# A change to a kernel

A Trainium2 kernel in raw Bass. Each change is traced through the code before it is run; then its result is given, and at the end why.

## The inputs

From the reference program:

~~~python
D_MODEL = 2048
BATCH = 1
SEQ = 128
DEPTH = 2
DEC_BATCH = 1
DEC_SEQ = 128
PAST_LEN = 128
GRID_W = 64
HEAD_DIM = 64
BLK = 128
A_HEADS = 8
A_KV_HEADS = 2
A_GROUP = A_HEADS // A_KV_HEADS
WIN = 128
DIFF_HEADS = 4
DIFF_V_DIM = 2 * HEAD_DIM
NA_HEADS = 8
NA_ROWS = 8
NA_COLS = 16
F_GROUPS = 4
F_GROUP_W = 128
N_BRANCH = 4
BR_W = A_HEADS * HEAD_DIM
IN_W = A_HEADS * HEAD_DIM + 2 * A_KV_HEADS * HEAD_DIM + 2 * DIFF_HEADS * 2 * HEAD_DIM + DIFF_HEADS * DIFF_V_DIM + 3 * NA_HEADS * HEAD_DIM + F_GROUPS * F_GROUP_W
N_GROUPS = 4
EXP_PER_GROUP = 4
N_EXPERTS = N_GROUPS * EXP_PER_GROUP
TOP_K = 2
D_EXPERT = 256
ROPE_BASE = 10000.0
EPS = 1e-6
NEG = -1e30
kernel_name = 'hybrid_diffusion_prefix_trunk_step'
F32 = jnp.float32
_drawn_inputs = setup_inputs
def setup_inputs(seed: int = 0) -> dict:
    key = jax.random.key(seed)
    ks = iter(jax.random.split(key, 40))
    def nrm(shape, scale=1.0):
        return jax.random.normal(next(ks), shape, F32) * scale
    D = D_MODEL
    return {
        'x_prompt': nrm((BATCH, SEQ, D)),
        'x_sample': nrm((DEC_BATCH, DEC_SEQ, D)),
        'cache_attn_k': nrm((DEC_BATCH, DEPTH, PAST_LEN, A_KV_HEADS, HEAD_DIM)),
        'cache_attn_v': nrm((DEC_BATCH, DEPTH, PAST_LEN, A_KV_HEADS, HEAD_DIM)),
        'cache_diff_k': nrm((DEC_BATCH, DEPTH, PAST_LEN, DIFF_HEADS, 2, HEAD_DIM)),
        'cache_diff_v': nrm((DEC_BATCH, DEPTH, PAST_LEN, DIFF_HEADS, DIFF_V_DIM)),
        'cache_na_k': nrm((DEC_BATCH, DEPTH, PAST_LEN, NA_HEADS, HEAD_DIM)),
        'cache_na_v': nrm((DEC_BATCH, DEPTH, PAST_LEN, NA_HEADS, HEAD_DIM)),
        'c': nrm((DEC_BATCH, D)),
        'c_ctx': nrm((D,)),
        'w_mod': nrm((DEPTH, D, 6 * D), D ** -0.5),
        'b_mod': nrm((DEPTH, 6 * D), 0.01),
        'norm1_g': 1.0 + nrm((DEPTH, D), 0.05),
        'w_in': nrm((DEPTH, D, IN_W), D ** -0.5),
        'attn_sink': nrm((DEPTH, A_HEADS)),
        'diff_lambda': nrm((DEPTH, 4, HEAD_DIM), 0.1),
        'diff_sub_g': 1.0 + nrm((DEPTH, DIFF_V_DIM), 0.05),
        'na_rpb': nrm((DEPTH, NA_HEADS, 2 * NA_ROWS - 1, 2 * NA_COLS - 1), 0.1),
        'w_branch': nrm((DEPTH, N_BRANCH, BR_W, D), BR_W ** -0.5),
        'w_gate': nrm((DEPTH, D, N_BRANCH * D), D ** -0.5),
        'b_gate': nrm((DEPTH, N_BRANCH * D), 0.01),
        'w_out': nrm((DEPTH, D, D), D ** -0.5),
        'norm2_g': 1.0 + nrm((DEPTH, D), 0.05),
        'w_router_group': nrm((DEPTH, D, N_GROUPS), D ** -0.5),
        'b_router_group': nrm((DEPTH, N_GROUPS), 0.01),
        'w_router_expert': nrm((DEPTH, D, N_EXPERTS), D ** -0.5),
        'b_router_expert': nrm((DEPTH, N_EXPERTS), 0.01),
        'w_exp_gate': nrm((DEPTH, N_EXPERTS, D, D_EXPERT), D ** -0.5),
        'w_exp_up': nrm((DEPTH, N_EXPERTS, D, D_EXPERT), D ** -0.5),
        'w_exp_down': nrm((DEPTH, N_EXPERTS, D_EXPERT, D), D_EXPERT ** -0.5),
        'final_g': 1.0 + nrm((D,), 0.05),
    }
def setup_inputs(seed=0):
    import zlib
    import numpy as np
    out = dict(_drawn_inputs(seed))
    spreads = {}
    factors = {'b_gate': 3.48,
     'b_router_group': 3.093,
     'attn_sink': 8.0,
     'na_rpb': 2.879,
     'b_router_expert': 3.01}
    for name, (base, spread) in spreads.items():
        noise = np.random.default_rng([zlib.crc32(name.encode()), seed]).standard_normal(out[name].shape)
        drawn = base * np.exp(spread * noise) if base else spread * noise
        out[name] = __import__('jax').numpy.asarray(drawn.astype(out[name].dtype))
    for name, factor in factors.items():
        out[name] = (out[name] * factor).astype(out[name].dtype)
    return out
~~~

## The kernel

This version passes the check below. Parts that the changes do not touch are left out, as marked.

~~~python
import math
from contextlib import ExitStack
import numpy as np
import concourse.bass as bass
from concourse import mybir
F32 = mybir.dt.float32
F32R = mybir.dt.float32r
U32 = mybir.dt.uint32
I32 = mybir.dt.int32
ALU = mybir.AluOpType
ACT = mybir.ActivationFunctionType
AX = mybir.AxisListType
P = 128
TILES = 2
PROMPT, SAMPLE = 0, 1
COLS = 512
KB = 4
RAW_SLOTS = 4
SPLIT_SLOTS = 2
# ... lines 20 to 23 left out
EPS = 1e-6
# ... lines 25 to 32 left out
        self.at = {}
        self.loop = None
        self.first = False
    def next(self, name):
        k = self.at.get(name, 0)
        self.at[name] = k + 1
        if self.loop is None:
            return k
        register, first, start, rates = self.loop
        return (register - first) * rates.get(name, 0) + k
    def done(self, name):
        k = self.next(name)
        self.at[name] -= 1
        return k
# ... lines 47 to 90 left out
    which = np.tile(np.arange(16, dtype=np.float32), (P, 1))
# ... lines 92 to 97 left out
    places, at = {}, 0
# ... lines 99 to 102 left out
def trunk(nc, io, places, sizes):
    D = io["x_prompt"].shape[2]
    DEPTH = io["attn_sink"].shape[0]
    NK = D // P
    NE, DE, IN_W = sizes
    NCH = D // COLS
    MODS = 6 * D // COLS
    UPC = NK // KB
    FIRST = 2 * D // COLS
    def mod_stage(l, stage):
        spans = {"fourier": [(l, MODS - 4, MODS - 3)], "attention": [(l, MODS - 3, MODS)]}
        if l + 1 < DEPTH:
            spans = {"fourier": [(l, MODS - 4, MODS - 2)], "attention": [(l, MODS - 2, MODS), (l + 1, 0, 4)],
                     "norm": [(l + 1, 4, FIRST)]}
# ... lines 117 to 120 left out
    STORES = 1 + 2 * NCH
    STAGES = ("fourier", "attention", "norm", "turn back")
    MOD_ORDER = [(0, c) for c in range(FIRST)] + [m for l in range(DEPTH) for s in STAGES for m in mod_stage(l, s)]
# ... lines 124 to 129 left out
    DOWN = GROUP_N * NCH
    LAYER_CHUNKS = IN_CHUNKS + 1 + (2 * 4 + NCH) * NCH + NE + DOWN
    ROWS = 2 * KB
    EARLY = range(3, 3 + SPLIT_SLOTS * HALVES)
    W_OUT_SLOTS = {"unit": NCH} | {f"{n}{i}": NCH // RAW_SLOTS for n in ("in", "split") for i in range(RAW_SLOTS)}
    LAM = [0.8 - 0.6 * math.exp(-0.3 * l) for l in range(DEPTH)]
    with ExitStack() as ctx:
        spot = [(nc.sbuf_base + 31) // 32 * 32]
        def place(name, shape, dtype=F32, at=None):
            size = 4 * int(np.prod(shape[1:]))
            where = spot[0] if at is None else at
            t = nc.alloc_sbuf_tensor_at(name, shape, dtype, offset=where)
            if at is None:
                spot[0] += (size + 31) // 32 * 32
            return t
# ... lines 145 to 148 left out
        x = place("x", [P, TILES, D])
# ... lines 150 to 155 left out
        region = spot[0]
# ... lines 157 to 160 left out
        final_gain = place("final_gain", [P, D], at=mix)
        in_mod_w = place("in_mod_w", [P, 2, KB, COLS], at=region)
        in_mod_acc = place("in_mod_acc", [P, DENSE, 2, COLS], at=region + 16384)
        gate_mod_w = [place(f"gate_mod_w{i}", [P, KB, COLS], at=a) for i, a in enumerate((region + 32768, mix + 8192))]
        gate_mod_acc = place("gate_mod_acc", [P, 2, 2, COLS], at=mix)
        spot[0] += 4 * TILES * D
        hid_high = place("hid_high", [P, NE * 2, TILES, P], F32R, at=region)
        hid_low = place("hid_low", [P, NE * 2, TILES, P], F32R, at=region + 4 * NE * 2 * TILES * P)
        gate_row = place("gate_row", [P, TILES, D], at=mix)
        mixer_row = place("mixer_row", [P, TILES, D], at=region + 40960)
        merged_t_high = place("merged_t_high", [P, KB, TILES, P], F32R, at=region + 57344)
        merged_t_low = place("merged_t_low", [P, KB, TILES, P], F32R, at=region + 61440)
        normed = place("normed", [P, TILES, D], at=region + 4 * NE * 4 * TILES * P - 16384)
        router_raw = place("router_raw", [P, NK, 20], at=region + 32768)
        qk_t = place("qk_t", [P, 2, 12, P], at=mix)
        hankel = place("hankel", [P, C_H, P], at=mix + 8 * 12 * P)
        e_buf = place("e_buf", [P, 2, 1024])
        ones_at = spot[0] - 8192
        sig = place("sig", [P, TILES, COLS], at=spot[0] - 8192)
        prod = place("prod", [P, TILES, COLS], at=spot[0] - 4096)
# ... lines 181 to 194 left out
        gains = place("gains", [P, 2 * DEPTH, NK])
        scale_t = place("scale_t", [P, NK, TILES])
        cond = place("cond", [P, NK, 32])
        sub_g = place("sub_g", [P, DEPTH])
        sinks = place("sinks", [P, DEPTH, A_H])
        small = place("small", [P, 128])
        spans = place("spans", [P, 2, NE], I32, at=spot[0] - 256)
        numbers = place("numbers", [P, 3 * P], at=region)
        sort = place("sort", [P, TILES, 2 * P], at=region + 2048)
        ranks = place("ranks", [P, 256], at=region + 4096)
        diag = place("diag", [P, 2, COLS], at=full_at)
        sort_windows = place("sort_windows", [P, TILES, GROUP_N, P], at=region + 12288)
        by_token = place("by_token", [P, TILES, D], at=region + 16384)
        unsort_rest = place("unsort_rest", [P, TILES, P], F32R, at=region + 4 * NE * 4 * TILES * P)
# ... lines 209 to 211 left out
        router_b = place("router_b", [P, DEPTH, 20])
        route = place("route", [P, TILES, 96], at=region + 32768 + 240 * NK)
        ones = place("ones", [P, P], at=region + 66560)
        picked = place("picked", [P, TILES, 8])
# ... lines 216 to 221 stand in the diff
        esum = small[:, 32:40]
        rsum = small[:, 40:48]
        esink = small[:, 48:56]
        unit_cond = small[:, 96:104].rearrange("p (k w) -> p k w", w=2)
        sub_sq, sub_rstd = small[:, 56:60], small[:, 60:64]
# ... lines 227 to 241 left out
        chunk_read, gate_ready = sem("chunk_read"), sem("gate_ready")
# ... lines 243 to 250 left out
        squares, mean_ready, root_ready, normed_ready = sem("squares"), sem("mean_ready"), sem("root_ready"), sem("normed_ready")
# ... lines 252 to 260 left out
        sub_squares, sub_mean, sub_root, sub_ready, sub_turned = sem("sub_squares"), sem("sub_mean"), sem("sub_root"), sem("sub_ready"), sem("sub_turned")
# ... lines 262 to 273 left out
        out_sorted_high, out_back, added = sem("out_sorted_high"), sem("out_back"), sem("added")
# ... lines 275 to 303 left out
        def _(sp):
# ... lines 305 to 324 left out
            sp.dma_start(normed[0:NK, 0, 0:P], io["c_ctx"].rearrange("(k p) -> k p", p=P)).then_inc(start_in, 16)
            sp.dma_start(normed[NK:2 * NK, 0, 0:P], io["c"].rearrange("a (k p) -> (a k) p", p=P)).then_inc(start_in, 16)
            for l in range(DEPTH):
                sp.dma_start(normed[0:MODS * 4, 0, (1 + l) * P:(2 + l) * P],
                             io["b_mod"][l].rearrange("(k p) -> k p", p=P)).then_inc(start_in, 16)
            for l in range(DEPTH):
                for i, n in enumerate(("norm1_g", "norm2_g")):
                    r = (2 * l + i) * NK
                    sp.dma_start(normed[r:r + NK, 0, 3 * P:4 * P],
# ... lines 334 to 340 left out
            for l in range(DEPTH):
# ... lines 342 to 345 left out
            for l in range(DEPTH):
                def operands():
                    if l:
                        sp.wait_ge(added, NCH * l)
# ... lines 350 to 377 left out
                def mixers():
                    beside = mod_stage(l, "fourier") + mod_stage(l, "attention")
                    load_mods(beside[:1])
                    sp.wait_ge(chunk_read, LAYER_CHUNKS * l + IN_CHUNKS + 1)
# ... lines 382 to 395 left out
                def gates(n):
                    for b in range(4):
                        for j in range(UPC):
                            load(unit("w_gate", (n + (l * 4 + b) * NCH) * UPC + j))
# ... lines 400 to 416 left out
                        load(unit("w_branch", n + (l * 4 + b) * NCH))
                        if b == 1 and not at.first:
                            w_out(n - 1)
                def gate_mod(n, e):
                    load_dense([z[:, :, :] for z in gate_mod_w], l * MODS + GATE_MODS + NCH * (e // UPC) + n, e % UPC)
                def w_out(quarter):
                    for m in range(NCH):
                        load(unit("w_out", (m + l * NCH) * UPC + quarter))
                at.rounds(sp, NCH, gates, W_OUT_SLOTS)
                w_out(NCH - 1)
# ... lines 427 to 431 left out
                def routing():
                    sp.dma_start(numbers[:, :], io["numbers"]).then_inc(numbers_in, 16)
                    load_mods(mod_stage(l, "norm") + mod_stage(l, "turn back"))
# ... lines 435 to 444 left out
                def down(n):
                    for j in range(NE * DE // P // KB):
                        load(unit("w_exp_down", (n + l * NCH) * (NE * DE // P // KB) + j))
                at.rounds(sp, NCH, down)
            sp.wait_ge(added, NCH * DEPTH)
            sp.dma_start(final_gain[:, :], io["final_g"].rearrange("(a n) -> a n", a=1).broadcast_to([P, D])).then_inc(final_in, 16)
# ... lines 451 to 454 left out
            sp.wait_ge(cache_stored, 16 * 6 * DEPTH)
        @block.scalar
        def _(act):
            at = Cursor()
            def split_high(width=COLS):
                slot, part = at.parity("unit", RAW_SLOTS), at.parity("unit", SPLIT_SLOTS)
# ... lines 461 to 463 left out
                for h in range(HALVES):
                    need(act, unit_used, (u - SPLIT_SLOTS) * HALVES + h + 1)
                    ks = slice(h * HALF, (h + 1) * HALF)
                    act.activation(high_w[:, part, ks, 0:width], raw_w[:, slot, ks, 0:width], ACT.Copy).then_inc(high_ready, 1)
            def split_early(half):
                if half == 0:
                    act.wait_ge(raw_in[at.parity("unit", RAW_SLOTS)], at.done(f"in{at.parity('unit', RAW_SLOTS)}") * 16 + 16)
                slot, part, u = at.parity("unit", RAW_SLOTS), at.parity("unit", SPLIT_SLOTS), at.done("unit")
                act.wait_ge(unit_used, (u - SPLIT_SLOTS) * HALVES + half + 1)
                ks = slice(half * HALF, (half + 1) * HALF)
                act.activation(high_w[:, part, ks, :], raw_w[:, slot, ks, :], ACT.Copy).then_inc(high_ready, 1)
                if half == HALVES - 1:
                    at.next("unit")
                    at.next(f"in{slot}")
# ... lines 478 to 489 stand in the diff
                    act.wait_ge(norm_full, at.next("norm_group") + 1)
                    act.activation(in_high[:, g * KB:(g + 1) * KB, t, :],
                                   full[:, i % 2, :].rearrange("p (k n) -> p k n", n=P), ACT.Copy).then_inc(norm_high, 1)
# ... lines 493 to 505 stand in the diff
                    act.wait_ge(unit_used, (at.done("unit") - after) * HALVES)
                    for t in range(TILES):
                        dst, src = proj[:, t, bass.ds(col, width)], banks[copy_proj.pair * 2 + t][:, 0:width]
                        if isinstance(col, int) and col == AQ:
# ... lines 510 to 514 left out
                        copied.then_inc(chunk_read, 1)
                at.at["chunk"] = at.at.get("chunk", 0) - 1
                mods_done()
                def w_in_pair(i):
                    for h in range(2):
# ... lines 520 to 524 left out
                        else:
                            at.next("chunk")
# ... lines 527 to 541 left out
                for t in (SAMPLE, PROMPT):
                    n = at.next("fourier")
                    act.wait_ge(f_first, n + 1)
                    for g in range(2):
                        for part, scale in ((0, 1.0 / P), (1, -1.0 / P)):
                            src = banks[g][:, :].rearrange("p (g c n) -> p g c n", g=2, c=2)[:, :, part, :]
                            dst = e_buf[:, t, g * 512:(g + 1) * 512].rearrange("p (g c n) -> p g c n", g=2, c=2)[:, :, part, :]
# ... lines 549 to 564 left out
                def exps(G):
# ... lines 566 to 572 left out
                    for r in range(4):
                        bank, c = score_row(G, r, t)
                        k = 4 * (G % 2) + r
                        done = act.activation(e_buf[:, G % 2, r * w:(r + 1) * w], bank[:, c:c + w], ACT.Exp,
                                              bias=neg_top[:, k:k + 1], accum_out=esum[:, k:k + 1])
# ... lines 578 to 592 left out
                for G, (j, b, t, g) in enumerate(GROUPS):
# ... lines 594 to 600 left out
                    elif g == 1:
                        n = at.next("sub")
                        act.wait_ge(pv_done, NG * l + G + 1)
                        for h in range(B_H):
# ... lines 605 to 612 stand in the diff
                        copy_qk(j + 2)
                def gate_pair(b):
                    return (l * LAYER_CHUNKS + IN_CHUNKS + 1 + 2 * b) % 2
                def sigmoids(b, after, done_s, width=COLS):
                    act.wait_ge(unit_used, (at.done("unit") - after) * HALVES)
                    need(act, chunk_read, at.done("chunk") - 1)
# ... lines 619 to 623 left out
                def gates(n):
                    for b in range(4):
# ... lines 626 to 634 left out
                        at.next("chunk")
                        split_high()
                        sigmoids(gate_pair(b), 1, chunk_read)
                        at.next("chunk")
# ... lines 639 to 651 left out
                def w_out_splits():
                    for m in range(NCH):
                        split_high()
                        at.next("chunk")
                at.rounds(act, NCH, gates, W_OUT_SLOTS | {"chunk": NCH, "merged": TILES})
                split_high()
                split_high()
                merged_copies()
                split_high()
# ... lines 661 to 668 stand in the diff
                    act.activation(by_token[:, i % 2, i // 2 * COLS:(i // 2 + 1) * COLS], banks[i % 2][:, :], ACT.Copy).then_inc(back_copied, 1)
                for i in range(2):
                    copy_back(i)
                act.wait_ge(route_top, 2 * l + 1)
                for t in range(TILES):
                    done = act.activation(route[:, t, 64:68], route[:, t, 0:4], ACT.Exp, bias=route[:, t, 41:42],
                                          accum_out=route[:, t, 42:43])
# ... lines 676 to 680 left out
                mods_done.units += UPC * len(mod_stage(l, "norm") + mod_stage(l, "turn back"))
# ... lines 682 to 698 left out
                def gate_values(pair, after):
                    act.wait_ge(unit_used, (at.done("unit") - after) * HALVES)
                    need(act, chunk_read, at.done("chunk") - 1)
# ... lines 702 to 708 left out
                def window_piece(j, first):
                    at.next("window")
                    if first is not None:
                        act.wait_ge(unit_used, (at.done("unit") - UPC + 1) * HALVES)
                        ks = slice(j * KB, (j + 1) * KB)
                        act.activation(win_high[:, ks, :], by_slot[:, ks, bass.ds(first, P)], ACT.Copy).then_inc(window_high, 1)
                def experts(g):
                    first = None if at.first else act.value_load(spans[0:1, 0, bass.ds(g * PER, 1)], min_val=0, max_val=P)
                    for h in range(PER):
# ... lines 718 to 737 left out
                        at.next("chunk")
# ... lines 739 to 756 left out
                def down_pair(i):
                    for h in range(2):
                        for g in range(GROUP_N):
# ... lines 760 to 763 left out
                            else:
                                at.next("sorted_out")
                            at.next("chunk")
# ... lines 767 to 774 stand in the diff
            def split_low(width=COLS, beside=None):
                slot, part = at.parity("unit", RAW_SLOTS), at.parity("unit", SPLIT_SLOTS)
                u = at.next("unit")
                for h in range(HALVES):
                    dve.wait_ge(high_ready, u * HALVES + h + 1)
                    ks = slice(h * HALF, (h + 1) * HALF)
                    dve.tensor_tensor(low_w[:, part, ks, 0:width], raw_w[:, slot, ks, 0:width],
                                      high_w[:, part, ks, 0:width].bitcast(F32), ALU.subtract).then_inc(low_ready[slot], 1)
# ... lines 783 to 792 left out
            def dense_product(acc, weights, row, fresh):
                if fresh:
                    return dve.tensor_scalar(acc, weights, row, None, ALU.mult)
                return dve.scalar_tensor_tensor(acc, weights, row, acc, ALU.mult, ALU.add)
            def dense_store(layer, c, chunks, sums):
                dve.wait_ge(dense_summed, at.next("dense_store") + 1)
                own = mod[:, layer, bass.ds(4 * c, 4 * chunks), :]
                dve.tensor_tensor(own, own, sums.rearrange("p (k w) -> p k w", w=2), ALU.add).then_inc(dense_stored, 1)
            def split_early(half):
                slot, part, u = at.parity("unit", RAW_SLOTS), at.parity("unit", SPLIT_SLOTS), at.done("unit")
                dve.wait_ge(high_ready, u * HALVES + half + 1)
                ks = slice(half * HALF, (half + 1) * HALF)
                dve.tensor_tensor(low_w[:, part, ks, :], raw_w[:, slot, ks, :], high_w[:, part, ks, :].bitcast(F32),
# ... lines 806 to 813 left out
            def mod_store(layer, c):
# ... lines 815 to 817 left out
                dve.tensor_tensor(own, own, mod_bank[:, 0:8].rearrange("p (k w) -> p k w", w=2), ALU.add).then_inc(mod_stored, 1)
            def mod_step(units):
                for unit in range(max(units, 1)):
                    if at.done("mod_store") < at.done("mod_copy"):
                        mod_store(*MOD_ORDER[at.done("mod_store")])
                    if units:
                        at.at["mod_unit"] = at.done("mod_unit") + 1
                    if at.done("mod_unit") // UPC > at.done("mod_copy"):
# ... lines 826 to 835 stand in the diff
                if l or which:
                    root_mean_square()
                dve.drain()
                dve.scalar_tensor_tensor(scale_t[:, :, :], mod[:, l, scale:scale + NK, :], 1.0,
                                         gains[:, gain, :].unsqueeze(2).broadcast_to([P, NK, 2]), ALU.add, ALU.mult)
                def low(i):
                    t, g = i // KB, i % KB
                    dve.wait_ge(norm_high, at.next("norm_low") + 1)
                    dst = slice(g * KB, (g + 1) * KB)
                    dve.tensor_tensor(in_low[:, dst, t, :], full[:, i % 2, :].rearrange("p (k n) -> p k n", n=P),
                                      in_high[:, dst, t, :].bitcast(F32), ALU.subtract).then_inc(norm_low, 1)
                def scaled(t):
                    dve.tensor_scalar(normed[:, t, :], x[:, t, :], rstd[:, t:t + 1], None, ALU.mult).then_inc(normed_ready, 1)
                scaled(0)
                for i in range(2 * KB):
# ... lines 851 to 854 left out
                    for k in range(KB):
                        kk = g * KB + k
                        dst = by_token_t[:, kk, t, :] if which else full[:, i % 2, k * P:(k + 1) * P]
                        done = dve.tensor_scalar(dst, turn_banks[i % 2][:, k * P:(k + 1) * P],
                                                 scale_t[:, kk, t:t + 1], mod[:, l, shift + kk, t:t + 1], ALU.mult, ALU.add)
# ... lines 860 to 871 left out
            dve.tensor_copy(mod[:, :, :, :].rearrange("p l k w -> p (l k) w"),
                            mod_bank[:, 32:32 + DEPTH * MODS * 4].unsqueeze(2).broadcast_to([P, DEPTH * MODS * 4, 2]))
            dve.tensor_copy(gains[:, :, :].rearrange("p l k -> p (l k)"), mod_bank[:, 224:224 + 4 * NK])
            dve.tensor_tensor(cond[:, :, 0:2].rearrange("p k w -> p w k"),
                              mod_bank[:, 0:2 * NK].rearrange("p (w k) -> p w k", w=2),
                              sig[:, 0, 0:2 * NK].rearrange("p (w k) -> p w k", w=2), ALU.mult).then_inc(cond_ready, 1)
            root_mean_square()
# ... lines 879 to 883 left out
            dve.wait_ge(vectors_in, 16 * 4 * DEPTH)
            for l in range(DEPTH):
                dve.tensor_scalar(sub_g[:, l:l + 1], sub_g[:, l:l + 1], 1.0 - LAM[l], None, ALU.mult)
            for l in range(DEPTH):
                norm(l, 0)
                def w_in_pair(i):
# ... lines 890 to 902 left out
                    at.next("chunk")
                    at.next("chunk")
# ... lines 905 to 907 left out
                at.next("chunk")
                dve.wait_ge(chunk_read, LAYER_CHUNKS * l + IN_CHUNKS + 1)
                cos, sin = (constant("rope")[:, i * 32:(i + 1) * 32].rearrange("p (x f) -> p x f", x=2) for i in range(2))
                for a, n in ((AQ, 10), (BQ, 16)):
# ... lines 912 to 916 left out
                    dve.tensor_tensor(u, one, s, ALU.mult)
                    dve.tensor_tensor(v, two, s, ALU.mult)
                    dve.drain()
                    dve.tensor_tensor(one, one, c, ALU.mult)
                    dve.tensor_tensor(two, two, c, ALU.mult)
                    dve.drain()
                    dve.tensor_tensor(one, one, v, ALU.subtract)
                    dve.tensor_tensor(two, two, u, ALU.add).then_inc(roped, 1)
# ... lines 925 to 927 left out
                dve.tensor_tensor(quad[:, :, 0, :], quad[:, :, 0, :], quad[:, :, 1, :], ALU.mult)
                dve.drain()
                dve.tensor_reduce(lam_sum, quad[:, :, 0, :], AX.X, ALU.add).then_inc(lam_sum_ready, 1)
                dve.wait_ge(hankel_in, 64 * (l + 1))
                dve.tensor_tensor(hankel[:, :, :], hankel[:, :, :], mask.unsqueeze(1).broadcast_to([P, C_H, P]), ALU.add).then_inc(hankel_ready, 1)
                def out_rest(first, step, t, source, scale=None):
                    n = at.next("out")
                    dve.wait_ge(out_high, n + 1)
                    s = slice(first, first + step * (source.shape[1] - 1) + 1, step)
                    if scale is None:
                        done = dve.tensor_tensor(br_low[:, s, t, :], source, br_high[:, s, t, :].bitcast(F32), ALU.subtract)
                    else:
                        done = dve.scalar_tensor_tensor(br_low[:, s, t, :], source, scale, br_high[:, s, t, :].bitcast(F32),
                                                        ALU.mult, ALU.subtract)
# ... lines 942 to 950 left out
                dve.tensor_scalar(lam, lam, LAM[l], None, ALU.add)
                def tops(G):
# ... lines 953 to 965 left out
                    dve.tensor_scalar(neg_top[:, k:k + 4], top[:, k:k + 4], -1.0, None, ALU.mult).then_inc(top_ready, 1)
                def weights(G):
# ... lines 968 to 970 left out
                    if b == "A":
                        dve.tensor_tensor(esum[:, k:k + 4], esum[:, k:k + 4], esink[:, k:k + 4], ALU.add)
                        dve.drain()
                    dve.reciprocal(rsum[:, k:k + 4], esum[:, k:k + 4])
                    dve.drain()
                    e = e_buf[:, G % 2, 0:4 * w].rearrange("p (r n) -> p r n", n=w)
                    if b == "B":
                        odd = rsum[:, k + 1:k + 4:2]
                        dve.tensor_scalar(odd, odd, lam, None, ALU.mult)
                        dve.drain()
                        for h in range(2):
                            dve.tensor_scalar(e[:, 2 * h + 1, :], e[:, 2 * h + 1, :], rsum[:, k + 2 * h + 1:k + 2 * h + 2], None, ALU.mult)
                        dve.drain()
                        for h in range(2):
                            done = dve.scalar_tensor_tensor(e[:, 2 * h, :], e[:, 2 * h, :], rsum[:, k + 2 * h:k + 2 * h + 1],
                                                            e[:, 2 * h + 1, :], ALU.mult, ALU.subtract)
                    else:
                        done = dve.tensor_tensor(e, e, rsum[:, k:k + 4].unsqueeze(2).broadcast_to([P, 4, w]), ALU.mult)
# ... lines 989 to 992 left out
                for G, (j, b, t, g) in enumerate(GROUPS):
# ... lines 994 to 998 left out
                    if b != "B":
                        first, step = (g, 2) if b == "A" else (8 + 2 * g, 1)
                        out_rest(first, step, t, banks[4][:, 0:2 * P].rearrange("p (k n) -> p k n", n=P))
# ... lines 1002 to 1010 stand in the diff
                                          sub_rstd.unsqueeze(2).broadcast_to([P, B_H, P]), ALU.mult).then_inc(sub_ready, 1)
                        out_rest(4, 1, t, banks[4][:, :].rearrange("p (k n) -> p k n", n=P), scale=sub_g[:, l:l + 1])
                    mod_step(0)
                def merge(pair, b, n, after):
                    at.next("chunk")
                    dve.drain()
                    dve.wait_ge(chunk_read, at.next("chunk"))
# ... lines 1018 to 1020 left out
                    cols = bass.ds(n * COLS, COLS)
                    for t in range(TILES):
                        dst = merged[:, t, :] if b == 0 else prod[:, t, :]
                        done = dve.tensor_tensor(dst, banks[2 * pair + t][:, :], sig[:, t, :], ALU.mult)
                    if b:
                        dve.drain()
                        done = dve.tensor_tensor(merged[:, :, :], merged[:, :, :], prod[:, :, :], ALU.add)
                    done.then_inc(chunk_read, 1)
# ... lines 1029 to 1031 left out
                def add_to_x(m, after):
                    at.next("chunk")
# ... lines 1034 to 1036 left out
                    cols = slice(m * COLS, (m + 1) * COLS)
                    for t in range(TILES):
                        dve.tensor_tensor(prod[:, t, :], banks[2 * pair + t][:, :], mixer_row[:, t, cols], ALU.mult)
                    dve.drain()
                    dve.tensor_tensor(x[:, :, cols], x[:, :, cols], prod[:, :, :], ALU.add).then_inc(chunk_read, 1)
# ... lines 1042 to 1060 left out
                def gate_mod_store(c, n):
                    dense_store(l, GATE_MODS + NCH * c + n, 1, mod_bank[:, 8 * c:8 * c + 8])
                def gates(n):
                    r = at.next("bg")
                    for b in range(4):
                        later = b or not at.first
                        for j in range(UPC):
# ... lines 1068 to 1075 left out
                            if b == 2 and j < 2 and not at.first:
                                add_to_x(NCH - 2 + j, 2)
# ... lines 1078 to 1094 left out
                at.at["chunk"] = LAYER_CHUNKS * l + IN_CHUNKS + 1
                at.rounds(dve, NCH, gates, {n: k for n, k in W_OUT_SLOTS.items() if n == "unit"} | {"chunk": NCH + 2, "merged": TILES, "dense_store": 1})
                split_low()
                split_low()
                merge(proj_pair(3), 3, NCH - 1, 2)
# ... lines 1100 to 1106 left out
                gate_mod_store(1, NCH - 1)
# ... lines 1108 to 1110 left out
                norm(l, 1, len(mod_stage(l, "norm")) * UPC // (2 * KB))
                dve.wait_ge(routed, l + 1)
                logits = banks[4][:, 0:64].rearrange("p (t n) -> p t n", t=2)
                for a, n, c in ((0, 4, 0), (8, 16, 4)):
                    dve.tensor_tensor(route[:, :, a:a + n], logits[:, :, c:c + n],
                                      router_b[:, l, c:c + n].unsqueeze(1).broadcast_to([P, 2, n]), ALU.add)
                dve.drain()
                def best(cols):
                    for t in range(TILES):
                        dve.max(picked[:, t, :], route[:, t, cols])
                    dve.drain()
                    for t in range(TILES):
                        dve.max_index(picked_at[:, t, :], picked[:, t, :], route[:, t, cols])
                    dve.drain()
                best(slice(0, 8))
                dve.tensor_copy(route[:, :, 40:41], picked_at[:, :, 0:1])
                dve.tensor_scalar(route[:, :, 41:42], picked[:, :, 0:1], -1.0, None, ALU.mult).then_inc(route_top, 1)
# ... lines 1128 to 1130 left out
                    dve.tensor_scalar(groups_of[:, t, 0:4], constant("which")[:, 0:4], route[:, t, 40:41], None, ALU.is_equal)
                    done = dve.tensor_scalar(groups_of[:, t, 4:9], constant("which")[:, 0:5], route[:, t, 40:41], None, ALU.is_gt)
# ... lines 1133 to 1137 left out
                dve.tensor_scalar(route[:, :, 48:64], route[:, :, 24:40], 1e30, -1e30, ALU.mult, ALU.add)
                dve.tensor_tensor(route[:, :, 24:40], route[:, :, 24:40], route[:, :, 8:24], ALU.mult)
# ... lines 1140 to 1184 left out
                    dve.tensor_scalar(comb[:, t, :], constant("which"), route[:, t, 44:45], route[:, t, 46:47], ALU.is_equal, ALU.mult)
                    dve.tensor_scalar(route[:, t, 48:64], constant("which"), route[:, t, 45:46], route[:, t, 47:48], ALU.is_equal, ALU.mult)
                dve.drain()
                dve.tensor_tensor(comb[:, :, :], comb[:, :, :], route[:, :, 48:64], ALU.add).then_inc(comb_ready, 1)
# ... lines 1189 to 1205 left out
                def hidden(pair, e):
# ... lines 1207 to 1212 left out
                    done.then_inc(chunk_read, 1)
                def hid_rest(e, bank):
                    dve.wait_ge(hid_high_ready, at.next("hid") + 1)
                    cols = bass.ds(e * 512, 512)
# ... lines 1217 to 1255 left out
                def sorted_rest(pair):
# ... lines 1257 to 1261 left out
                    done.then_inc(chunk_read, 1)
                def add_back(n, out):
                    dve.drain()
                    dve.wait_ge(out_back, at.next("add_back") * GROUP_N + GROUP_N)
                    cols = bass.ds(n * COLS, COLS)
# ... lines 1267 to 1269 left out
                    dve.tensor_tensor(x[:, :, cols], x[:, :, cols], prod[:, :, :], ALU.add).then_inc(added, 1)
# ... lines 1271 to 1292 left out
            for t in range(TILES):
                dve.scalar_tensor_tensor(x[:, t, :], x[:, t, :], rstd[:, t:t + 1], final_gain[:, :], ALU.mult, ALU.mult).then_inc(final_scaled, 1)
        @block.tensor
        def _(pe):
            at = Cursor()
            def chunk(highs, lows, first_block, blocks, width=COLS, bias=None):
                pair = at.parity("chunk", 2)
                need(pe, chunk_read, at.next("chunk") - 1)
                for j in range(blocks // KB):
                    part, slot = at.parity("unit", SPLIT_SLOTS), at.parity("unit", RAW_SLOTS)
# ... lines 1303 to 1357 left out
            def norm(mods=0, routes=False):
                for i in range(2 * KB):
                    t, g = i // KB, i % KB
                    n = at.next("norm_group")
                    if g == 0:
                        pe.wait_ge(normed_ready, at.next("norm") + 1)
# ... lines 1364 to 1375 left out
            pe.wait_ge(start_in, 16 * (3 + DEPTH + 2 * DEPTH))
# ... lines 1377 to 1379 left out
            turn(mod_bank, 224, normed[0:4 * NK, 0, 3 * P:4 * P], 4 * NK).then_inc(start_turned, 1)
# ... lines 1381 to 1386 left out
            for l in range(DEPTH):
# ... lines 1388 to 1396 left out
                pe.wait_ge(chunk_read, LAYER_CHUNKS * l + IN_CHUNKS + 1)
# ... lines 1398 to 1531 left out
                def gates(n):
                    for b in range(4):
# ... lines 1534 to 1537 left out
                        if b == 0 and not at.first:
                            pe.wait_ge(chunk_read, at.done("chunk") - 1)
# ... lines 1540 to 1551 left out
                pe.wait_ge(chunk_read, at.done("chunk"))
# ... lines 1553 to 1625 left out
                def hid_turn(bank, half):
                    n = at.next("hid")
                    pe.wait_ge(chunk_read, at.done("chunk") - half)
# ... lines 1629 to 1633 left out
                def expert_chunk(turned_bank, piece, row, windows):
                    pair = at.parity("chunk", 2)
                    need(pe, chunk_read, at.next("chunk") - 1)
                    for j in range(UPC):
# ... lines 1638 to 1645 left out
                        part, slot = at.parity("unit", SPLIT_SLOTS), at.parity("unit", RAW_SLOTS)
                        at.next("unit")
                        u = at.next(f"split{slot}")
                        for k in range(KB):
# ... lines 1650 to 1652 left out
                            high, low = high_w[:, part, k, :], low_w[:, part, k, :]
# ... lines 1654 to 1680 left out
                def down_units(pair, g, windows):
                    for unit in (2 * g, 2 * g + 1):
                        part, slot = at.parity("unit", SPLIT_SLOTS), at.parity("unit", RAW_SLOTS)
                        at.next("unit")
                        u = at.next(f"split{slot}")
                        for k in range(KB):
# ... lines 1687 to 1690 left out
                            for z in windows:
                                out = banks[2 * pair + z][:, :]
                                pe.matmul(out, hid_high[:, kk, z, :], high_w[:, part, k, :], start=first, stop=False)
                                pe.matmul(out, hid_high[:, kk, z, :], low_w[:, part, k, :], start=False, stop=False)
                                done = pe.matmul(out, hid_low[:, kk, z, :], high_w[:, part, k, :], start=False, stop=last)
# ... lines 1696 to 1706 left out
                def back(out, g, sorted_chunks):
                    pe.wait_ge(chunk_read, sorted_chunks)
                    if g == 0:
                        need(pe, added, at.next("back") - 1)
                    of_windows(counts[g], lambda windows: back_products(out, g, windows))
                def down_pair(i):
                    for h in range(2):
                        for g in range(GROUP_N):
                            pair = at.parity("chunk", 2)
                            need(pe, chunk_read, at.next("chunk") - 1)
                            of_windows(counts[g], lambda windows: down_units(pair, g, windows))
                            if g or h or not at.first:
                                back(back_banks[h if g else (h + 1) % 2], (g - 1) % GROUP_N, at.done("chunk") - 1)
                at.rounds(pe, NCH // 2, down_pair)
# ... lines 1721 to 1727 stand in the diff
                for i in range(ROWS):
                    t, g = i // KB, i % KB
                    need(pool, row_summed, 2 * ROWS * l + i - 1 if i > 1 else 0)
                    for k in range(KB):
# ... lines 1732 to 1737 stand in the diff
                    t, g = i // KB, i % KB
                    need(pool, row_summed, 2 * KB * (2 * l + 1) + i - 1 if i > 1 else 0)
                    for k in range(KB):
# ... lines 1741 to 1746 stand in the diff
    const, places, pick, numbers = shape_constants()
    nc = bacc.Bacc("TRN2", target_bir_lowering=False, num_devices=1, dynamic_dma_scratch_size=64)
    arrays = {n: np.ascontiguousarray(a) for n, a in inputs.items()}
# ... lines 1750 to 1753 left out
    def units(name, w):
        k, n = w.shape[-2:]
        cols = min(COLS, n)
        w = w.reshape(-1, k // (KB * P), KB, P, n // cols, cols)
        arrays[name] = np.ascontiguousarray(w.transpose(0, 4, 1, 3, 2, 5)).reshape(-1, P, KB * cols)
# ... lines 1759 to 1777 left out
    io = {n: nc.dram_tensor("in_" + n, a.shape, F32, kind="ExternalInput").ap() for n, a in arrays.items()}
    io |= {n: nc.dram_tensor("out_" + n, s, F32, kind="ExternalOutput").ap() for n, s in outs.items()}
# ... lines 1780 to 1782 left out
~~~

## The check

Each version is built for the chip and then run in the instruction-level simulator with its race detector on. The run must end, and the outputs must be finite and agree with the reference within bounds. A version can fail by a data race, a semaphore race, a deadlock, NaN or inf, wrong values, a read of memory that it has not written, or a refusal by the build. The simulator fills memory that was never written with NaN and refuses most reads of bytes that still belong to an earlier tile.

## Change 1, to the kernel above

~~~diff
--- before.py
+++ after.py
@@ -216,6 +216,8 @@
         picked_at = place("picked_at", [P, TILES, 8], U32)
         assert spot[0] <= nc.sbuf_usable_end, spot[0] - nc.sbuf_usable_end
         sum_sq, rstd = small[:, 0:2], small[:, 2:4]
+        parts_sq = small[:, 64:68].rearrange("p (a t) -> p a t", a=2)
+        minus_half = small[:, 72:76]
         lam_sum, lam_exp, lam = small[:, 4:6], small[:, 6:8], small[:, 8:9]
         top = small[:, 16:24]
         neg_top = small[:, 24:32]
@@ -478,12 +480,11 @@
             def mods_done():
                 act.wait_ge(mod_used, mods_done.units)
             mods_done.units = UPC * FIRST
-            def root_mean_square():
+            LAST = D - COLS
+            def sum_squares(part):
+                cols = slice(LAST, D) if part else slice(0, LAST)
                 for t in range(TILES):
-                    act.activation(normed[:, t, :], x[:, t, :], ACT.Square, accum_out=sum_sq[:, t:t + 1]).then_inc(squares, 1)
-                    act.drain()
-                act.wait_ge(mean_ready, at.next("norm") + 1)
-                act.activation(rstd, rstd, ACT.Sqrt).then_inc(root_ready, 1)
+                    act.activation(normed[:, t, cols], x[:, t, cols], ACT.Square, accum_out=parts_sq[:, part, t:t + 1]).then_inc(squares, 1)
             def norm():
                 for i in range(2 * KB):
                     t, g = i // KB, i % KB
@@ -493,13 +494,11 @@
             act.wait_ge(start_turned, 1)
             act.activation(sig[:, 0, 0:2 * NK], mod_bank[:, 0:2 * NK], ACT.Sigmoid).then_inc(cond_sig, 1)
             act.wait_ge(x_ready, 32)
-            root_mean_square()
+            sum_squares(0)
+            sum_squares(1)
             act.wait_ge(pick_in, 16)
             act.activation(pick[:, :, :], proj[0:36, 0, 0:4 * P].rearrange("p (b n) -> p b n", b=4), ACT.Copy).then_inc(pick_ready, 1)
             for l in range(DEPTH):
-                if l:
-                    act.wait_ge(added, NCH * l)
-                    root_mean_square()
                 norm()
                 def copy_proj(col, width, after):
                     at.next("chunk")
@@ -605,8 +604,6 @@
                             done = act.activation(p_t[:, h, :], banks[4][:, h * P:(h + 1) * P], ACT.Square,
                                                   accum_out=sub_sq[:, h:h + 1])
                         done.then_inc(sub_squares, 1)
-                        act.wait_ge(sub_mean, n + 1)
-                        act.activation(sub_rstd, sub_rstd, ACT.Sqrt).then_inc(sub_root, 1)
                         act.wait_ge(sub_turned, n + 1)
                         out_copy(4, 1, t, banks[4][:, :].rearrange("p (k n) -> p k n", n=P), scale=sub_g[:, l:l + 1])
                     if g == 1 and j + 2 < len(jobs()):
@@ -661,8 +658,10 @@
                 split_high()
                 at.at["chunk"] += NCH
                 at.at["row"] = 2 * ROWS * l + ROWS
+                act.wait_ge(chunk_read, at.done("chunk") - 1)
+                sum_squares(0)
                 act.wait_ge(chunk_read, at.done("chunk"))
-                root_mean_square()
+                sum_squares(1)
                 at.at["norm_group"] += 2 * KB
                 def copy_back(i):
                     act.wait_ge(back_turned, at.next("back_turned") + 1)
@@ -767,8 +766,10 @@
                 at.at["sorted_out"] = at.at.get("sorted_out", 0) - 1
                 at.rounds(act, NCH // 2, down_pair)
                 sorted_out((first_pair + 1) % 2, 0)
-            act.wait_ge(added, NCH * DEPTH)
-            root_mean_square()
+                act.wait_ge(added, NCH * l + NCH - 1)
+                sum_squares(0)
+                act.wait_ge(added, NCH * l + NCH)
+                sum_squares(1)
         @block.vector
         def _(dve):
             at = Cursor()
@@ -826,10 +827,10 @@
                         mod_copy()
             def root_mean_square():
                 n = at.next("norm")
-                dve.wait_ge(squares, 2 * n + 2)
-                dve.tensor_scalar(sum_sq, sum_sq, 1.0 / D, EPS, ALU.mult, ALU.add)
-                dve.drain()
-                dve.reciprocal(rstd, sum_sq).then_inc(mean_ready, 1)
+                dve.wait_ge(squares, 4 * n + 4)
+                dve.tensor_tensor(sum_sq, parts_sq[:, 0, :], parts_sq[:, 1, :], ALU.add)
+                dve.drain()
+                dve.tensor_scalar(sum_sq, sum_sq, 1.0 / D, EPS, ALU.mult, ALU.add).then_inc(mean_ready, 1)
                 dve.wait_ge(root_ready, n + 1)
             def norm(l, which, mod_units=0):
                 shift, scale, gain = 48 * which, 48 * which + 16, 2 * l + which
@@ -1002,9 +1003,7 @@
                     elif g == 1:
                         n = at.next("sub")
                         dve.wait_ge(sub_squares, n + 1)
-                        dve.tensor_scalar(sub_sq, sub_sq, 1.0 / P, EPS, ALU.mult, ALU.add)
-                        dve.drain()
-                        dve.reciprocal(sub_rstd, sub_sq).then_inc(sub_mean, 1)
+                        dve.tensor_scalar(sub_sq, sub_sq, 1.0 / P, EPS, ALU.mult, ALU.add).then_inc(sub_mean, 1)
                         dve.wait_ge(sub_root, n + 1)
                         dve.tensor_tensor(p_t[:, 0:B_H, :],
                                           banks[4][:, :].rearrange("p (h n) -> p h n", n=P),
@@ -1721,7 +1720,16 @@
                 back(back_banks[1], GROUP_N - 1, at.done("chunk"))
         @block.gpsimd
         def _(pool):
+            def norm_root(n):
+                pool.wait_ge(mean_ready, n + 1)
+                pool.tensor_tensor(rstd, sum_sq, minus_half[:, 0:TILES], ALU.pow).then_inc(root_ready, 1)
+            pool.memset(minus_half, -0.5)
+            pool.drain()
+            norm_root(0)
             for l in range(DEPTH):
+                for n in range(2 * l, 2 * l + 2):
+                    pool.wait_ge(sub_mean, n + 1)
+                    pool.tensor_tensor(sub_rstd, sub_sq, minus_half, ALU.pow).then_inc(sub_root, 1)
                 pool.wait_ge(pv_done, NG * (l + 1))
                 pool.wait_ge(dense_stored, STORES * l + 1)
                 pool.memset(ones[:, :], 1.0)
@@ -1732,6 +1740,7 @@
                         done = pool.tensor_scalar(diag[:, i % 2, k * P:(k + 1) * P], ident,
                                                   mod[:, l, 32 + g * KB + k, t:t + 1], None, ALU.mult)
                     done.then_inc(mixer_diag_ready, 1)
+                norm_root(2 * l + 1)
                 pool.wait_ge(routed, l + 1)
                 pool.wait_ge(mod_stored, MOD_ORDER.index((l, MODS - 1)) + 1)
                 for i in range(2 * KB):
@@ -1741,6 +1750,7 @@
                         done = pool.tensor_scalar(diag[:, i % 2, k * P:(k + 1) * P], ident,
                                                   mod[:, l, 80 + g * KB + k, t:t + 1], None, ALU.mult)
                     done.then_inc(gate_diag_ready, 1)
+                norm_root(2 * l + 2)
 def kernel(**inputs):
     import concourse.bacc as bacc
     from concourse.bass_utils import run_bass_kernel_spmd
~~~

### Trace

1. The diff, hunk by hunk.
 - Layout: adds `parts_sq = small[:, 64:68]` and `minus_half = small[:, 72:76]`.
 - ScalarE: `root_mean_square` becomes `sum_squares(part)` over columns 0:1536 or 1536:2048. The Sqrt, its waits and the per-tile drains go.
 - ScalarE start: both parts run after `x_ready`; the per-layer call at the top of the loop goes.
 - Sub-norm: ScalarE no longer waits `sub_mean` or increments `sub_root`.
 - After w_out: `sum_squares(0)` follows `chunk_read` at `done - 1`, and `sum_squares(1)` follows `done`.
 - Layer end: part 0 follows `added` 4l+3, part 1 follows 4l+4.
 - VectorE: waits `squares` 4n+4, adds the parts, scales, increments `mean_ready`. The sub-norm loses its reciprocal.
 - GpSimd: `minus_half` memset, `norm_root`, and `ALU.pow` for `rstd` and `sub_rstd`.

2. New names. `small` columns in print: `sum_sq` 0:2, `rstd` 2:4, `lam_sum` 4:6, `lam_exp` 6:8, `lam` 8:9, `top` 16:24, `neg_top` 24:32, `esum` 32:40, `rsum` 40:48, `esink` 48:56, `sub_sq` 56:60, `sub_rstd` 60:64, `unit_cond` 96:104. Columns 64:68 and 72:76 meet none of them; lines 227 to 241 are left out. `parts_sq` views as [P, 2, 2]. ScalarE writes all four columns before VectorE passes `squares` 4n+4. `minus_half` is written by memset and followed by `pool.drain()` before `norm_root(0)`. Nothing is read unwritten.

3. Operands. The added GpSimd instructions touch only `small`, which is SBUF, so its lack of a PSUM port does not matter. The shapes agree: [P,2] for `rstd`, [P,4] for `sub_rstd`. Whether `pow` is accepted for a two-tensor GpSimd instruction, the Trainium skill does not say. The arithmetic is right: (sum/D + EPS)^-0.5 equals the old Sqrt of a reciprocal.

4. Counts. Each norm has two parts of two tiles, hence four `squares`. n=0: VectorE waits 4. For l=0, norm 1 waits 8 and norm 2 waits 12; at l=1, norms 3 and 4 wait 16 and 20. ScalarE supplies 4 at the start, 4 after w_out and 4 at each layer end: 4 + 8·2 = 20. GpSimd serves `norm_root` 0, then 1, 2, then 3, 4, so `mean_ready` and `root_ready` match. For `sub`, GpSimd takes n = 2l and 2l+1, the two B jobs with `g == 1`.

5. Can GpSimd's queue order deadlock? In layer l it serves the subs, then the mixer diagonals, then `norm_root(2l+1)`, then waits `routed`, makes gate diagonals, then `norm_root(2l+2)`. Attention precedes the mixer rows, w_out precedes norm 2l+1, and the down products precede norm 2l+2. Each request comes in that order, so no cycle appears.

6. Reuse of the small cells. `sum_sq` is overwritten for n+1 only after VectorE passed `root_ready` n+1, after GpSimd's read. GpSimd overwrites `rstd` after the next `mean_ready`, which follows the VectorE drain placed behind the old `scaled` reads. ScalarE rewrites `sub_sq` only after passing `sub_turned`, downstream of `sub_ready` and thus of `sub_root`. These close.

7. The drains removed between the squares: the four activations write disjoint `normed` pieces and disjoint accumulator cells, and none reads another's output. Each carries its own `squares` increment. No hazard there.

8. Does the earlier part 0 write bytes still in use? `normed` is an overlay, so the map is needed. `which` has 16 entries, and the down loop has NE·DE/512 units against two units for each of four groups, so NE = 16. `normed` starts at region + 4·16·4·2·128 − 16384 = region + 49152 and has 16384 bytes. Tile 0 is 49152..57344; tile 1 is 57344..65536.
 Part 0 writes 1536·4 = 6144 bytes per tile: 49152..55296 and 57344..63488.

9. Layer end. `hid_low` is region + 32768..65536, 1024 bytes per `kk`. Tile 0 of `normed` covers kk 16..23 (group 2), tile 1 kk 24..31 (group 3). The fourth column chunk's groups 2 and 3 may still read these when `added` reaches 4l+3, since PE issues the third chunk's last `back` just after the fourth chunk's group 0. But ScalarE has first issued `sorted_out((first_pair + 1) % 2, 0)`, the copy of the last down chunk's result. That copy must wait for the last down products, and ScalarE is FIFO, so `sum_squares(0)` is behind it. The body is left out, but a copy of that bank needs that wait. x columns 0:1536 are complete after three adds. This place closes.

10. After w_out, against VectorE. `mixer_row` is region + 40960..57344; its tile 1 is exactly `normed` tile 0. The remaining add, m=3, reads `mixer_row[:, t, 1536:2048]`; for tile 1 that is 55296..57344. Part 0 stops at 55296, so these are disjoint. x columns 1536:2048 are not read by part 0 either. The split is correct as far as VectorE goes.

11. After w_out, against TensorE. `merged_t_high` is region + 57344, 4·2·128·4 = 4096 bytes: 57344..61440. `merged_t_low` is 61440..65536. Part 0's tile 1 writes 57344..63488: all of `merged_t_high` and the first half of `merged_t_low`. Who still reads them? `w_out(quarter)` loads one unit for each m = 0..3 of the same quarter; KB = 4 blocks of merged_t are the other operand of every m. The m=3 product therefore reads the whole pair.

12. Is m=3 finished when `act.wait_ge(chunk_read, at.done("chunk") - 1)` passes? At that line the cursor counts all four final w_out chunks. `done` means the m=3 add; `done - 1` means `add_to_x(2)`, whose x add carries `.then_inc(chunk_read, 1)`. That add reads the m=2 bank pair. PE's gate `need(pe, chunk_read, at.next("chunk") - 1)` lets m=3 start once m=1 was read, so m=3 runs on the other pair while m=2 is added. The old wait for `done` covered it, because the m=3 add needs the m=3 products.

13. Could another printed wait order it? ScalarE's last act before is `split_high()` for m=3, which waits `unit_used` for `u - SPLIT_SLOTS`, the m=1 unit, and is itself a producer for the m=3 product. `merged_copies` is earlier. `mods_done` does not stand here. On VectorE the wait inside `add_to_x` is left out (1034 to 1036), as are lines 1100 to 1106 and 1108 to 1110; `after` counts units still allowed outstanding, and m=2 needs only its own unit. `gate_mod_store(1, NCH - 1)` waits `dense_summed`, whose place in PE's stream is not printed. No printed line makes the m=2 add wait for m=3.

14. So the ScalarE write of `normed[:, 1, 0:1536]` and PE's m=3 reads of `merged_t_high` and `merged_t_low` share SBUF bytes with no order between them. The Trainium skill's overview states that engines are parallel and only semaphores order them. It is met first in layer 0, after the last w_out quarter. If m=3 is late, its sums would also be wrong, but the detector meets the overlap first.

15. Weighing: counts, GpSimd order and small cells close; the layer-end overlap closes by ScalarE's final copy. The w_out overlap stays open, reduced only by the unseen waits around `add_to_x`. The forecast is a data race on the merged_t overlay.

Verdict before the run: it fails with a data race (chance of passing: 23 in 100).

### Result

The version failed with a data race.

~~~text
RaceCondition: Single-core race (core 0)
WRITE(normed_75) without proper synchronization with prior op READ(merged_t_high_73) which is PE instruction #3941, but this WRITE is only synchronized with PE instructions through #3939.
Prior Instruction I-12743 :  PE Matmult out=[dt.float32@bank0_set:[[512, 128], [1, 512]]] in=[dt.float32r@low_w_51_set+2048:[[4096, 128], [1, 512]], dt.float32r@merged_t_high_73_set:[[1024, 128], [1, 128]]] start_tensor_calc=False stop_tensor_calc=False tile_size=(128, 128) tile_position=(0, 0) 
Current Instruction I-2885 : ACT Activation out=[dt.float32@normed_75_set+2048:[[4096, 128], [1, 1536]], dt.float32@small_100_set+65:[[128, 128], [1, 1]]] in=[dt.float32@x_53_set+2048:[[4096, 128], [1, 1536]], 0, 1, 0] func=ActivationFunctionType.Square  update:S[squares]++1
~~~

## Trying a fix

Steps 11 to 14 found this fault. `normed_75` at +2048 for 1536 columns is part 0's tile 1; PE #3941 reads `merged_t_high_73` beyond #3939, the last synchronized instruction. A repair can supply PE's completion of the final unit before `sum_squares(0)`; `unit_used` counts it.

~~~diff
--- before.py
+++ after.py
@@ -660,4 +660,5 @@
                 at.at["row"] = 2 * ROWS * l + ROWS
                 act.wait_ge(chunk_read, at.done("chunk") - 1)
+                act.wait_ge(unit_used, at.done("unit") * HALVES)
                 sum_squares(0)
                 act.wait_ge(chunk_read, at.done("chunk"))
~~~

All four final `split_high()` calls precede the wait, so its count includes both halves of the m=3 unit. Its products need no later ScalarE work, so no deadlock is expected. Part 0 stays separate from the last add, which uses disjoint columns. The remaining risks are left-out count changes or a fault at the layer end hidden by this one, where the final `sorted_out` likely supplies the needed wait. A pass is more likely than not. Chance of passing: 80 in 100.

The patched version read memory that it had not written, or went out of bounds.

~~~text
RuntimeError: Attempt to read data for sbuf tensor small_100 (id: 57) accessed memory that's potentially conflicting with
  - spans_101 (line 141, 
~~~

### A second try, on top of the first

The run shows the first fault gone: the race no longer appears, and a second fault that it hid stops the run. The message is cut, but names `small_100` and `spans_101`. `small` has 128 columns, 512 bytes, and `spans` starts at `spot[0] - 256`, which is column 64. Its 2·16 integers take 128 bytes, columns 64:96. The change put `parts_sq` at 64:68 and `minus_half` at 72:76, inside it. Once routing writes `spans`, a later read of either meets its bytes. A repair can use columns outside `spans`. `parts_sq` can share `esum` 32:36: attention's reads there precede VectorE's later `chunk_read` increments, and the next exponentials wait for `top_ready`, after the norm's sum. `minus_half` must persist, so it takes 12:16, which no printed name uses and which is likely free.

~~~diff
--- before.py
+++ after.py
@@ -217,6 +217,6 @@
         assert spot[0] <= nc.sbuf_usable_end, spot[0] - nc.sbuf_usable_end
         sum_sq, rstd = small[:, 0:2], small[:, 2:4]
-        parts_sq = small[:, 64:68].rearrange("p (a t) -> p a t", a=2)
-        minus_half = small[:, 72:76]
+        parts_sq = small[:, 32:36].rearrange("p (a t) -> p a t", a=2)
+        minus_half = small[:, 12:16]
         lam_sum, lam_exp, lam = small[:, 4:6], small[:, 6:8], small[:, 8:9]
         top = small[:, 16:24]
~~~

Neither new range meets columns 64:96, no space is added and every semaphore count stays. The sums and the attention's `esum` alternate in time under existing waits, while `minus_half` keeps its constant from start to end. The remaining risks are a left-out name in 12:16, which would spoil the exponent, and a fault at the layer end that the run had not reached. Both look smaller than the chance of a pass. Chance of passing: 77 in 100.

The patched version passed the check.

The run confirms both repairs together: the wait on `unit_used` cures the race, and the new columns clear `spans`. The wait gives up part 0's overlap with the m=3 products and also holds tile 0, which needs no such order; its overlap with the last add stays. The second try put the read too widely: `parts_sq` is written anew by ScalarE before each sum, whereas `minus_half` is written once and read after `spans` has taken its bytes. The cut message does not show which instruction read. That 12:16 is free was a guess at left-out lines. Sharing `esum` at 32:36 rests in part on the wait for `top_ready` inside `exps`, which is also left out, and was not tested alone. The patched version was not run on a chip.

## Why change 1 failed

The rule, that engines run in parallel and only semaphores order them, is the Trainium skill's overview, and it calls unsynchronised access to the same memory a real hazard. Before the change, `act.wait_ge(chunk_read, at.done("chunk"))` came before all squares, and the m=3 add needs the m=3 products.

The second fault has its own rule: a tile placed with `at=` owns bytes that its neighbour's name also covers. Columns of a tile are free only if no placed tile overlays them for as long as their values are needed. Before the change no printed name of `small` used 64:96, so `spans` could stand there.

A late m=3 product on a chip could read squares as its operand (not run).

The trace in hindsight. The forecast was right. Steps 11 to 14 decided it, and the first message settles step 13's doubt about unseen waits for the instruction that it names. Step 2 was false: it compared the new columns with the slices of `small` but passed over the printed line `spans = place("spans", [P, 2, NE], I32, at=spot[0] - 256)`, so step 15 was wrong to let the small cells close. The race hid that fault until the first repair. Step 9 rested on the left-out body of `sorted_out`; the patched version still writes `normed` at the layer end and passes.

To carry over. When a change moves a write earlier by relaxing a wait by one chunk, check the scratch destination's overlaid bytes, not only the data being read, against every engine that the old wait also held back, such as the matrix products behind the last add. Check new columns in a shared tile against placed overlays as well as against its named slices.
